# A change to a kernel

A Trainium2 kernel in raw Bass. Each change is traced through the code before it is run; then its result is given, and at the end why.

## The inputs

From the reference program:

~~~python
D_MODEL = 1024
BATCH = 1
SEQ = 256
DEPTH = 1
DEC_BATCH = 1
DEC_SEQ = 256
PAST_LEN = 128
GRID_W = 64
NA_HEADS = 8
NA_HEAD_DIM = 64
NA_WIDTH = NA_HEADS * NA_HEAD_DIM
NA_ROWS = 8
NA_COLS = 16
NA_KEY_COLS = 2 * NA_COLS
SG_WIDTH = 512
SG_GROUPS = 4
SG_GROUP_DIM = SG_WIDTH // SG_GROUPS
SG_CHUNK = 128
CV_WIDTH = 512
CV_KERNEL = 31
IN_WIDTH = 3 * NA_WIDTH + 2 * SG_WIDTH + 2 * CV_WIDTH
SPLIT_POINTS = (NA_WIDTH, 2 * NA_WIDTH, 3 * NA_WIDTH, 3 * NA_WIDTH + SG_WIDTH,
                3 * NA_WIDTH + 2 * SG_WIDTH, 3 * NA_WIDTH + 2 * SG_WIDTH + CV_WIDTH)
N_BRANCH = 3
N_EXPERTS = 16
N_GROUPS = 4
EXPERTS_PER_GROUP = N_EXPERTS // N_GROUPS
TOP_K = 2
EXPERT_FF = 512
ALPHA = (2 * DEPTH) ** 0.25
BETA = (8 * DEPTH) ** -0.25
LN_EPS = 1e-5
NEG_INF = -1e30
kernel_name = "hybrid_na_sgmlp_conv_moe_encoder"
~~~

The reference program's inputs, by name, type and shape:

~~~text
x_prompt: float32 [1, 256, 1024]
x_sample: float32 [1, 256, 1024]
emb_ln_g: float32 [1024]
emb_ln_b: float32 [1024]
w_in: float32 [1, 1024, 3584]
b_in: float32 [1, 3584]
w_gate: float32 [1, 1024, 3072]
b_gate: float32 [1, 3072]
rpb: float32 [1, 8, 15, 31]
w_a_o: float32 [1, 512, 1024]
sg_ln_g: float32 [1, 512]
sg_ln_b: float32 [1, 512]
w_s: float32 [1, 4, 128, 128]
b_s: float32 [1, 4, 128]
w_b_o: float32 [1, 512, 1024]
conv_w: float32 [1, 31, 512]
conv_b: float32 [1, 512]
cv_ln_g: float32 [1, 512]
cv_ln_b: float32 [1, 512]
w_c_o: float32 [1, 512, 1024]
w_o: float32 [1, 1024, 1024]
b_o: float32 [1, 1024]
ln1_g: float32 [1, 1024]
ln1_b: float32 [1, 1024]
w_router: float32 [1024, 16]
b_router: float32 [16]
w_e1: float32 [1, 16, 1024, 512]
w_e3: float32 [1, 16, 1024, 512]
w_e2: float32 [1, 16, 512, 1024]
ln2_g: float32 [1, 1024]
ln2_b: float32 [1, 1024]
~~~

## The kernel

This version passes the check below. Parts that the changes do not touch are left out, as marked.

~~~python
from contextlib import ExitStack
import concourse.bass as bass
from concourse import mybir
P = 128
F32 = mybir.dt.float32
F32R = mybir.dt.float32r
I32 = mybir.dt.int32
ALU = mybir.AluOpType
ACT = mybir.ActivationFunctionType
AX = mybir.AxisListType
D = 1024
DC = D // P
T = 512
TT = T // P
SEQ = 256
W = 512
WC = W // P
GRID = 64
ROWS = SEQ // GRID
QCOLS = 16
KCOLS = 32
WINDOW = (0, 8, 24, 32)
PATTERN = (0, 1, 1, 2)
SHIFT = (0, -8, -16)
TAPS = 31
HALO = TAPS // 2
EXPERTS = 16
SLOTS = 128
FF = 512
ALPHA = 2.0 ** 0.25
EPS = 1e-5
QSCALE = 64 ** -0.5
RAW = 6
MORE = 6
SPLIT = 3
UNIT = 1024
C_IDENT, C_BEFORE, C_IOTA, C_ONES = 0, 128, 256, 384
C_TOKEN = 512
C_HIGHER = 516
C_MASK = 532
C_ALL = C_MASK + 3 * KCOLS
V_IN, V_GATE, V_CONVB, V_CVG, V_CVB, V_EMBG, V_EMBB, V_ALL = 0, 28, 52, 56, 60, 64, 72, 80
U_GLU, U_V, U_VSG, U_QK, U_USG = 0, 8, 12, 16, 24
U_MERGE = 28
U_WO = U_MERGE + 36
U_MOE = U_WO + 8
U_OVER = U_MOE + 12 * EXPERTS
class Banks:
    def __init__(self):
        self.used, self.full, self.at = [0] * 8, [0] * 8, {}
    def use(self, name, bank, unit=None):
        self.loop(1, 0, [(name, bank, unit)])
    def loop(self, times, units, uses):
        used, full = list(self.used), list(self.full)
        for name, bank, unit in uses:
            self.at[name] = [bank, used[bank], full[bank], unit, units]
            used[bank] += 1
            full[bank] += unit is None
        for name, bank, _ in uses:
            self.at[name] += [used[bank] - self.used[bank], full[bank] - self.full[bank]]
        self.used = [a + (b - a) * times for a, b in zip(self.used, used)]
        self.full = [a + (b - a) * times for a, b in zip(self.full, full)]
def plan_banks():
    b = Banks()
    b.use("vectors", 6)
    for c in range(DC):
        b.use(("x0T", c), c)
    b.use("w_s", 3)
# ... lines 69 to 94 left out
    for n in range(2):
        for t in range(TT):
            b.use(("mixed", n, t), 4 * n + t, U_WO + 4 * n + 3)
    for t in range(TT):
        for h in range(2):
# ... lines 100 to 105 left out
def encoder_layer(nc, A, out_prompt, out_sample):
    banks = plan_banks()
    ctx = ExitStack()
    m_used, m_full = list(banks.used), list(banks.full)
    def sem(name):
        return ctx.enter_context(nc.semaphore(name))
    x0_dram = nc.dram_tensor("x0_scratch", (T, D), F32).ap()
    v_dram = nc.dram_tensor("v_scratch", (T, W), F32).ap()
    rpb_dram = nc.dram_tensor("rpb_scratch", (QCOLS, A["rpb"].shape[1] * A["rpb"].shape[2] * A["rpb"].shape[3]),
                              F32).ap()
    x1_dram = nc.dram_tensor("x1_scratch", (T, D), F32).ap()
    y_dram = nc.dram_tensor("y_scratch", (2 * T, D), F32).ap()
    def sb(stack, name, shape, dt=F32):
        return stack.enter_context(nc.sbuf_tensor(name, [P] + shape, dt))
    raw = sb(ctx, "raw", [RAW, UNIT])
    w_hi = sb(ctx, "w_hi", [SPLIT, UNIT], F32R)
    w_lo = sb(ctx, "w_lo", [SPLIT, UNIT], F32R)
    const = sb(ctx, "const", [C_ALL])
    vec = sb(ctx, "vec", [V_ALL])
    conv_col = sb(ctx, "conv_col", [TAPS, WC])
    stats = sb(ctx, "stats", [TT, 2, 6])
    mv = sb(ctx, "mv", [TT, 2])
    rstd = sb(ctx, "rstd", [TT])
    var_eps = sb(ctx, "var_eps", [TT])
    minus_half = sb(ctx, "minus_half", [TT])
    mu_rstd = sb(ctx, "mu_rstd", [TT])
    overflow = sb(ctx, "overflow", [1], I32)
    neg_max = sb(ctx, "neg_max", [2, 4])
    exp_sum = sb(ctx, "exp_sum", [2, 4])
    exp_inv = sb(ctx, "exp_inv", [2, 4])
    ident = const[:, C_IDENT:C_IDENT + P]
    before = const[:, C_BEFORE:C_BEFORE + P]
    iota = const[:, C_IOTA:C_IOTA + P]
    ones = const[:, C_ONES:C_ONES + P]
    token = const[:, C_TOKEN:C_TOKEN + TT]
    mix = ExitStack()
    xT_hi = sb(mix, "xT_hi", [DC, T], F32R)
    xT_lo = sb(mix, "xT_lo", [DC, T], F32R)
    branch_hi = [sb(mix, f"branch{n}_hi", [WC, T], F32R) for n in range(2)]
    branch_lo = [sb(mix, f"branch{n}_lo", [WC, T], F32R) for n in range(2)]
    conv_in = sb(mix, "conv_in", [WC, 2, SEQ + 2 * HALO])
    conv = sb(mix, "conv", [WC, T])
    early = ExitStack()
    qT = sb(early, "qT", [WC, T])
    kT = sb(early, "kT", [WC, T])
    v_win = sb(early, "v_win", [2, 4, W])
    bias = sb(early, "bias", [WC, 4, P])
    probs = sb(early, "probs", [2, W])
    probsT = sb(early, "probsT", [W])
    vs = sb(early, "vs", [TT, W])
    w_sT = sb(early, "w_sT", [4, P])
    b_s = sb(early, "b_s", [4, P])
    sg_g = sb(early, "sg_g", [W])
    sg_b = sb(early, "sg_b", [W])
    bv = sb(early, "bv", [W])
    bvs = sb(early, "bvs", [W])
    tmp = sb(early, "tmp", [2, W])
    conv_odd = sb(early, "conv_odd", [W])
    early.close()
    first = ExitStack()
    x_in = sb(first, "x_in", [TT, D])
    rows_v = sb(first, "rows_v", [P])
    rows_c = sb(first, "rows_c", [P])
    w_s = sb(first, "w_s_in", [4, P])
    first.close()
    late = ExitStack()
    branch_hi.append(sb(late, "branch2_hi", [WC, T], F32R))
    branch_lo.append(sb(late, "branch2_lo", [WC, T], F32R))
    mT_hi = sb(late, "mT_hi", [DC, T], F32R)
    mT_lo = sb(late, "mT_lo", [DC, T], F32R)
    gate = sb(late, "gate", [2, 3, T])
    part = sb(late, "part", [2, T])
    merged = sb(late, "merged", [2, T])
    late.close()
    mix.close()
    x1 = sb(ctx, "x1", [TT, D])
    ln1_g = sb(ctx, "ln1_g", [D])
    ln1_b = sb(ctx, "ln1_b", [D])
    b_o = sb(ctx, "b_o", [D])
    residual = ExitStack()
    emb_g = sb(residual, "emb_g", [D])
    emb_b = sb(residual, "emb_b", [D])
    residual.close()
    moe = ExitStack()
    ln2_g = sb(moe, "ln2_g", [D])
    ln2_b = sb(moe, "ln2_b", [D])
    tail = ExitStack()
    y_in = sb(tail, "y_in", [TT, 2, D])
    tail.close()
    raw_more = sb(moe, "raw_more", [MORE, UNIT])
    w_router = sb(moe, "w_router_in", [DC, EXPERTS])
    b_router = sb(moe, "b_router_in", [EXPERTS])
    scoresT = sb(moe, "scoresT", [T])
    r_s = sb(moe, "r_s", [TT, 4, 4])
    r_sb = sb(moe, "r_sb", [TT, 4, 4])
    r_ge = sb(moe, "r_ge", [TT, 4, 4])
    r_rank = sb(moe, "r_rank", [TT, 4, 4])
    r_sel = sb(moe, "r_sel", [TT + 1, 4, 4])
    r_tmp = sb(moe, "r_tmp", [TT, 4, 4])
    r_kth = sb(moe, "r_kth", [TT, 4, 4])
    g_sum = sb(moe, "g_sum", [TT, 4])
    g_ge = sb(moe, "g_ge", [TT, 4])
    g_rank = sb(moe, "g_rank", [TT, 4])
    w_sum = sb(moe, "w_sum", [TT])
    w_inv = sb(moe, "w_inv", [TT])
    position = sb(moe, "position", [TT, EXPERTS])
    info = sb(moe, "info", [TT, EXPERTS, 4])
    most = sb(moe, "most", [1])
    onehot = sb(moe, "onehot", [2, TT, SLOTS])
    slot_token = sb(moe, "slot_token", [2], I32)
    slot_row = sb(moe, "slot_row", [2], I32)
    slot_gate = sb(moe, "slot_gate", [2])
    slot_none = sb(moe, "slot_none", [1])
    xg = sb(moe, "xg", [2, D])
    xgT_hi = sb(moe, "xgT_hi", [2, DC, SLOTS], F32R)
    xgT_lo = sb(moe, "xgT_lo", [2, DC, SLOTS], F32R)
    h_silu = sb(moe, "h_silu", [FF])
    h = sb(moe, "h", [FF])
    hT_hi = sb(moe, "hT_hi", [4, SLOTS], F32R)
    hT_lo = sb(moe, "hT_lo", [4, SLOTS], F32R)
    y = sb(moe, "y", [2, D])
    routing = ExitStack()
    x1T = sb(routing, "x1T", [DC, T])
    routing.close()
    psum = [ctx.enter_context(nc.psum_tensor(f"bank{b}", [P, 512], F32)) for b in range(8)]
    const_loaded = sem("const_loaded")
    rows_loaded = sem("rows_loaded")
    x_loaded = [sem(f"x_loaded{t}") for t in range(TT)]
    early_loaded = sem("early_loaded")
    rpb_copied = sem("rpb_copied")
    bias_loaded = sem("bias_loaded")
    raw_loaded = [sem(f"raw_loaded{s}") for s in range(RAW + MORE)]
    hi_cast = sem("hi_cast")
    lo_cast = sem("lo_cast")
    unit_used = sem("unit_used")
    psum_full = [sem(f"psum_full{b}") for b in range(8)]
    psum_free = [sem(f"psum_free{b}") for b in range(8)]
    dve_step = sem("dve_step")
    pool_step = sem("pool_step")
    pool_go = sem("pool_go")
    halo_zero = sem("halo_zero")
    var_ready = sem("var_ready")
    rstd_ready = sem("rstd_ready")
    x0_normal = sem("x0_normal")
    x0T_full = sem("x0T_full")
    x0_stored = sem("x0_stored")
    x0T_hi_done = sem("x0T_hi_done")
    product_ready = sem("product_ready")
    pool_conv = sem("pool_conv")
    v_stored = sem("v_stored")
    v_windows = sem("v_windows")
    bias_ready = sem("bias_ready")
    max_ready = sem("max_ready")
# ... lines 259 to 283 left out
    scaled = sem("scaled")
    x1_ready = [sem(f"x1_ready{t}") for t in range(TT)]
    x1_stored = sem("x1_stored")
    scores_turned = sem("scores_turned")
    selected = sem("selected")
# ... lines 289 to 300 left out
    out_ready = sem("out_ready")
    out_stored = sem("out_stored")
    def nth(j, per=0, i=None):
        return j if i is None or not per else i * per + j
    def bank(name):
        return psum[banks.at[name][0]]
    def filled(name, i=None):
        b, _, full, unit, units, _, more = banks.at[name]
        if unit is None:
            return psum_full[b], nth(full + 1, more, i)
        return unit_used, nth(unit + 1, units, i)
    def empty(name, i=None):
        b, used, _, _, _, more, _ = banks.at[name]
        return psum_free[b], nth(used, more, i)
    def drained(name, i=None):
        b, used, _, _, _, more, _ = banks.at[name]
        return psum_free[b], nth(used + 1, more, i)
    def frees(name):
        return psum_free[banks.at[name][0]]
    def fills(name):
        return psum_full[banks.at[name][0]]
    def raw_slot(j):
        if j < U_MOE:
            return raw[:, j % RAW, :]
        s = (j - U_MOE) % (RAW + MORE)
        return raw_more[:, s, :] if s < MORE else raw[:, s - MORE, :]
    def raw_there(j, per=0, i=None):
        if j < U_MOE:
            return raw_loaded[j % RAW], nth(16 * (j // RAW + 1), 16 * per // RAW, i)
        s, turn = (j - U_MOE) % (RAW + MORE), (j - U_MOE) // (RAW + MORE) + 1
        if s < MORE:
            return raw_loaded[RAW + s], nth(16 * turn, 16 * per // (RAW + MORE), i)
        return raw_loaded[s - MORE], nth(16 * (turn + U_MOE // RAW), 16 * per // (RAW + MORE), i)
    def m_filled(b, n):
        return psum_full[b], n + (m_full[b] + 1)
    def m_empty(b, n):
        return psum_free[b], n + m_used[b]
    def m_drained(b, n):
        return psum_free[b], n + (m_used[b] + 1)
    def tokens_of(t):
        return slice(t * P, (t + 1) * P)
    def grid(row, seq, col, cols):
        return row[:, seq * SEQ:(seq + 1) * SEQ].rearrange("p (r c) -> p r c", c=GRID)[:, :, col:col + cols]
    products = {WC - 1: probs, WC - 2: tmp}
    def added(c, k):
        return k if c == WC - 1 else TAPS - 1 + k
    squares = (bvs[:], sg_g[:], sg_b[:], conv_odd[:])
    conv_vare, conv_rstd, conv_newton = bvs[:], sg_g[:], sg_b[:]
    def column(at):
        return vec[:, at:at + 1]
    def unit_of(tile, j, cols):
        return tile[:, j % SPLIT, :].rearrange("p (c n) -> p c n", n=cols)
    def attended_out(g, h2, rows):
        return bank(("attended", g))[rows, :].rearrange(
            "p (j q) -> p j q", j=4)[:, :, 64 * h2:64 * h2 + 64].rearrange("p j (r c) -> p j r c", r=ROWS)
    def attended_in(tile, g, rows):
        seq = g % 2
        return tile[rows, g // 2, seq * SEQ:(seq + 1) * SEQ].rearrange("p (r j c) -> p j r c", r=ROWS, j=4)
    w_in = A["w_in"][0].rearrange("(c p) n -> p c n", p=P)
    w_gate = A["w_gate"][0].rearrange("(c p) n -> p c n", p=P)
    w_branch = [A[n][0].rearrange("(c p) n -> p c n", p=P) for n in ("w_a_o", "w_b_o", "w_c_o")]
    w_o = A["w_o"][0].rearrange("(c p) n -> p c n", p=P)
    w_e1 = A["w_e1"][0].rearrange("e (c p) n -> p e c n", p=P)
    w_e3 = A["w_e3"][0].rearrange("e (c p) n -> p e c n", p=P)
    w_e2 = A["w_e2"][0].rearrange("e (c p) n -> p e c n", p=P)
    in_chunk = {}
    for c in range(WC):
        in_chunk |= {U_GLU + 2 * c: 20 + c, U_GLU + 2 * c + 1: 24 + c,
                     U_QK + 2 * c: c, U_QK + 2 * c + 1: 4 + c, U_USG + c: 12 + c}
    block = ctx.enter_context(nc.Block())
    @block.sync
    def _(sp):
        def load(j, source, n, per=0, i=None):
            if RAW <= j < U_MOE:
                sp.wait_ge(lo_cast, nth(j - RAW + 1, per, i))
            if j >= U_MOE + MORE or (j >= U_MOE and i is not None):
                sp.wait_ge(lo_cast, nth(j - RAW - MORE + 1, per, i))
            sp.dma_start(raw_slot(j).rearrange("p (c n) -> p c n", n=n), source).then_inc(
                raw_there(j)[0], 16)
        for t in range(TT):
            x = (A["x_prompt"], A["x_sample"])[t // 2][0]
            sp.dma_start(x_in[:, t, :], x[tokens_of(t % 2), :]).then_inc(x_loaded[t], 16)
        copy, heads, table_row = rpb_dram.shape[1], A["rpb"].shape[2] * A["rpb"].shape[3], A["rpb"].shape[3]
        def load_bias(h2, hp, qr):
            for pat, j in ((0, 0), (1, 1), (2, 3)):
                at = (2 * hp + h2) * heads + (7 - qr) * table_row + 15 + SHIFT[pat]
                source = bass.AP(tensor=rpb_dram.tensor, offset=rpb_dram.offset + at,
                                 ap=[[copy - 1, QCOLS], [table_row, ROWS], [1, KCOLS]])
                rows = slice(64 * h2 + QCOLS * qr, 64 * h2 + QCOLS * (qr + 1))
                sp.dma_start(bias[rows, hp, j, :].rearrange("p (r c) -> p r c", r=ROWS), source).then_inc(
                    bias_loaded, 16)
        sp.wait_ge(rows_loaded, 16 * 9)
        for u in range(U_MERGE):
            if u == 6:
                for t in range(TT):
                    sp.wait_ge(x0_normal, t + 1)
                    sp.dma_start(x0_dram[tokens_of(t), :], x_in[:, t, :]).then_inc(x0_stored, 16)
                sp.wait_ge(x0_stored, 16 * TT)
                sp.wait_ge(*drained("w_s"))
# ... lines 400 to 403 left out
            if u == 17:
                for t in range(TT):
                    sp.wait_ge(*drained(("v", t)))
                    sp.dma_start(v_dram[tokens_of(t), :], vs[:, t, :]).then_inc(v_stored, 16)
            if u in (18, 19):
                seq = u - 18
# ... lines 410 to 417 left out
            else:
                k, col = (u - U_V, 1024) if u < U_VSG else (u - U_VSG, 2048)
                load(u, w_in[:, 2 * k:2 * k + 2, col:col + W], W)
        with sp.Fori(0, 2) as i:
            for r in range(2):
                u = U_MERGE + 9 * r
                for d in range(2):
                    for n in range(3):
                        load(u, w_gate[:, :, bass.ds(i * 512 + (n * D + (2 * r + d) * P), P)], P, 18, i)
                        u += 1
                for n in range(3):
                    load(u, w_branch[n][:, :, bass.ds(i * 512 + 2 * r * P, 2 * P)], 2 * P, 18, i)
                    u += 1
        for n in range(2):
            for k in range(4):
                load(U_WO + 4 * n + k, w_o[:, 2 * k:2 * k + 2, n * 512:(n + 1) * 512], 512)
        def load_expert(kind, j, e, per=0, i=None):
            for k in range(4):
                if kind == 2:
                    source = w_e2[:, e, 2 * (k % 2):2 * (k % 2) + 2, (k // 2) * 512:(k // 2 + 1) * 512]
                else:
                    source = (w_e1 if kind == 1 else w_e3)[:, e, 2 * k:2 * k + 2, :]
                if i is not None:
                    source = source.rearrange("p e c n -> p (e c) n")
                load(j + k, source, 512, per, i)
        sp.wait_ge(unit_used, U_WO)
        load_expert(1, U_MOE, 0)
        load_expert(3, U_MOE + 4, 0)
        load_expert(1, U_MOE + 8, 1)
        for t in range(TT):
            sp.wait_ge(x1_ready[t], 1)
            sp.dma_start(x1_dram[tokens_of(t), :], x1[:, t, :]).then_inc(x1_stored, 16)
        with sp.Fori(0, 7) as i:
            for q in range(2):
                j = U_MOE + 12 + 12 * q
                load_expert(2, j, bass.ds(i * 2 + q, 1), 24, i)
                load_expert(3, j + 4, bass.ds(i * 2 + (q + 1), 1), 24, i)
                if q == 0:
                    load_expert(1, j + 8, bass.ds(i * 2 + 2, 1), 24, i)
                else:
                    load_expert(1, j + 8, bass.ds(i * 2 + 3, 1), 24, i)
        j = U_MOE + 12 + 12 * 14
        load_expert(2, j, 14)
        load_expert(3, j + 4, 15)
        load_expert(2, j + 8, 15)
        sp.wait_ge(flag_ready, 1)
        with sp.register("over_sp") as reg:
            sp.reg_load(reg, overflow[0:1, 0:1])
            with sp.If(sp.snap(reg) > 0):
                with sp.Fori(0, EXPERTS) as e:
                    for b in range(3):
                        j = U_OVER + 12 * b
                        load_expert(1, j, bass.ds(e, 1), 36, e)
                        load_expert(3, j + 4, bass.ds(e, 1), 36, e)
                        load_expert(2, j + 8, bass.ds(e, 1), 36, e)
                sp.nop()
            with sp.Else():
                sp.nop()
        sp.wait_ge(all_stored, 1)
        for t in range(TT):
            for k in range(2):
                sp.dma_start(y_in[:, t, k, :], y_dram[k * T + t * P:k * T + (t + 1) * P, :]).then_inc(
                    y_loaded[t], 16)
        for t in range(TT):
            sp.wait_ge(out_ready, t + 1)
            o = (out_prompt, out_sample)[t // 2][0]
            sp.dma_start(o[tokens_of(t % 2), :], x1[:, t, :]).then_inc(out_stored, 16)
        sp.wait_ge(out_stored, 16 * TT)
    @block.scalar
    def _(act):
        act.dma_start(const[:], A["consts"]).then_inc(const_loaded, 16)
        for at, n, a in ((V_IN, 28, "b_in"), (V_GATE, 24, "b_gate"), (V_CONVB, 4, "conv_b"),
                         (V_CVG, 4, "cv_ln_g"), (V_CVB, 4, "cv_ln_b")):
            act.dma_start(rows_v[at:at + n, :], A[a][0].rearrange("(r c) -> r c", c=P)).then_inc(rows_loaded, 16)
        for at, a in ((V_EMBG, "emb_ln_g"), (V_EMBB, "emb_ln_b")):
            act.dma_start(rows_v[at:at + DC, :], A[a].rearrange("(r c) -> r c", c=P)).then_inc(rows_loaded, 16)
        act.dma_start(rows_c[0:TAPS * WC, :], A["conv_w"][0].rearrange("t (c p) -> (t c) p", p=P)).then_inc(
            rows_loaded, 16)
        act.dma_start(w_s[:], A["w_s"][0].rearrange("g t s -> t g s")).then_inc(rows_loaded, 16)
        def cast_hi(j, per=0, i=None):
            act.wait_ge(*raw_there(j, per, i))
            if j >= SPLIT:
                act.wait_ge(unit_used, nth(j - SPLIT + 1, per, i))
            act.copy(w_hi[:, j % SPLIT, :], raw_slot(j)).then_inc(hi_cast, 1)
        for t in range(TT):
# ... lines 503 to 506 left out
        act.wait_ge(*drained("vectors"))
        for c in range(DC + 1):
            if c < DC:
                if c >= WC:
                    act.wait_ge(*drained(("x0T", c - WC)))
# ... lines 512 to 520 left out
        def glu(c):
            if c:
                act.wait_ge(*drained(("glu_a", c - 1)))
            act.wait_ge(*filled(("glu_g", c)))
            act.activation(tmp[:, 0, :], bank(("glu_g", c))[:], ACT.Sigmoid,
                           bias=column(V_IN + 24 + c)).then_inc(frees(("glu_g", c)), 1)
        def keys(c):
            act.wait_ge(*filled(("k", c)))
            act.activation(kT[:, c, :], bank(("k", c))[:], ACT.Identity,
                           bias=column(V_IN + 4 + c)).then_inc(frees(("k", c)), 1)
        def queries(c):
            act.wait_ge(*filled(("q", c)))
            for s in range(2):
                tokens = slice(s * SEQ, (s + 1) * SEQ)
                o = act.activation(qT[:, c, tokens].rearrange("p (j r c) -> p r j c", j=4, r=ROWS),
                                   bank(("q", c))[:, tokens].rearrange("p (r j c) -> p r j c", j=4, r=ROWS),
                                   ACT.Identity, bias=column(V_IN + c))
            o.then_inc(frees(("q", c)), 1)
        def exp_rows(g):
            act.wait_ge(max_ready, g + 1)
            for j in range(4):
                key = probs[:, g % 2, j * P:(j + 1) * P]
                o = act.activation(key, key, ACT.Exp, bias=neg_max[:, g % 2, j:j + 1],
                                   accum_out=exp_sum[:, g % 2, j:j + 1])
            o.then_inc(exp_done, 1)
        def copy_probsT(g):
            act.wait_ge(*filled(("probsT", g)))
            if g:
                act.wait_ge(*filled(("attended", g - 1)))
            act.copy(probsT[:], bank(("probsT", g))[:]).then_inc(frees(("probsT", g)), 1)
        def split_attended(g):
            act.wait_ge(*filled(("attended", g)))
            for h2 in range(2):
                rows = slice(64 * h2, 64 * h2 + 64)
                o = act.copy(attended_in(branch_hi[0], g, rows), attended_out(g, h2, rows))
            o.then_inc(attn_hi, 1)
        def product(c, k):
            if k == 0:
                act.wait_ge(*drained(("glu_a", c)))
            if k >= 3:
                act.wait_ge(pool_conv, added(c, k - 2))
            out = (products[c][:, k % 2, :] if k else conv[:, c, :]).rearrange("p (s t) -> p s t", s=2)
            act.activation(out, conv_in[:, c, :, k:k + SEQ], ACT.Identity, scale=conv_col[:, k, c:c + 1],
                           bias=column(V_CONVB + c) if k == 0 else 0.0).then_inc(product_ready, 1)
        def gated_chunk_hi(c):
            act.wait_ge(gated, c + 1)
            act.copy(branch_hi[1][:, c, :], tmp[:, c % 2, :]).then_inc(gated_hi, 1)
# ... lines 568 to 616 left out
        with act.Fori(0, 2) as i:
            for r in range(2):
                u = U_MERGE + 9 * r
                for d in range(2):
                    for n in range(3):
# ... lines 622 to 628 left out
                        act.activation(gate[:, d, n, :], bank(name)[:], ACT.Sigmoid,
                                       bias=vec[:, bass.ds(i * 4 + (V_GATE + n * DC + 2 * r + d), 1)]).then_inc(
                            frees(name), 1)
                        u += 1
# ... lines 633 to 653 left out
        def split_xg(n, q):
            for half in range(2):
                act.wait_ge(*m_filled(M_XT + half, n))
                act.copy(xgT_hi[:, q, 4 * half:4 * half + 4, :],
                         psum[M_XT + half][:].rearrange("p (c n) -> p c n", c=4)).then_inc(xg_hi, 1)
        def silu(unit, n, h_before=None):
            act.wait_ge(unit_used, unit + 1)
            if h_before is not None:
                act.wait_ge(*m_drained(M_H3, h_before))
            act.activation(h_silu[:], psum[M_H1][:], ACT.Silu).then_inc(psum_free[M_H1], 1)
        def split_hT(n):
            act.wait_ge(*m_filled(M_HT, n))
            act.copy(hT_hi[:].rearrange("p c n -> p (c n)"), psum[M_HT][:]).then_inc(hT_hi_done, 1)
        def scale_y(unit, n, q, half):
            act.wait_ge(unit_used, unit + 1)
            act.wait_ge(*m_drained(M_INFO, n))
            act.activation(y[:, q, half * 512:(half + 1) * 512], psum[M_Y + half][:], ACT.Copy,
                           scale=slot_gate[:, q:q + 1]).then_inc(psum_free[M_Y + half], 1)
        def expert(n, q, j, per=0, i=None):
# ... lines 673 to 729 left out
    def _(dve):
        steps = [0, 0, None]
        def step(k=1):
            steps[0] += k
            return steps[0] if steps[2] is None else steps[2] * steps[1] + steps[0]
        def cast_lo(j, per=0, i=None):
            dve.wait_ge(hi_cast, nth(j + 1, per, i))
            dve.tensor_tensor(w_lo[:, j % SPLIT, :], raw_slot(j), w_hi[:, j % SPLIT, :].bitcast(F32),
                              ALU.subtract).then_inc(lo_cast, 1)
        def row_stats(x, t):
            halves = x.shape[-1] // 512
            for k in range(halves):
                dve.bn_stats(stats[:, t, k, :], x[:, k * 512:(k + 1) * 512]).then_inc(dve_step, 1)
            dve.wait_ge(dve_step, step(halves))
            dve.bn_aggr(mv[:, t, :], stats[:, t, 0:halves, :].rearrange("p k s -> p (k s)")).then_inc(dve_step, 1)
            dve.wait_ge(dve_step, step())
            return dve.tensor_scalar(var_eps[:, t:t + 1], mv[:, t, 1:2], EPS, None, ALU.add)
        def normalise(x, t, g, b):
            dve.tensor_scalar(x, x, mv[:, t, 0:1], rstd[:, t:t + 1], ALU.subtract, ALU.mult).then_inc(dve_step, 1)
            dve.wait_ge(dve_step, step())
            dve.tensor_tensor(x, x, g, ALU.mult).then_inc(dve_step, 1)
            dve.wait_ge(dve_step, step())
            return dve.tensor_tensor(x, x, b, ALU.add)
# ... lines 753 to 795 left out
        def glu(c):
            dve.wait_ge(*filled(("glu_a", c)))
            dve.wait_ge(*drained(("glu_g", c)))
            if c == 0:
                dve.wait_ge(halo_zero, 1)
            dve.scalar_tensor_tensor(
                out=conv_in[:, c, :, HALO:HALO + SEQ], in0=bank(("glu_a", c))[:].rearrange("p (s t) -> p s t", s=2),
                scalar=column(V_IN + 20 + c), in1=tmp[:, 0, :].rearrange("p (s t) -> p s t", s=2),
                op0=ALU.add, op1=ALU.mult).then_inc(frees(("glu_a", c)), 1)
# ... lines 805 to 820 left out
        def divide_probs(g):
            dve.wait_ge(exp_done, g + 1)
            dve.reciprocal(exp_inv[:, g % 2, :], exp_sum[:, g % 2, :]).then_inc(dve_step, 1)
            dve.wait_ge(dve_step, step())
            row = probs[:, g % 2, :].rearrange("p (j k) -> p j k", j=4)
            dve.tensor_tensor(row, row, exp_inv[:, g % 2, :].unsqueeze(2).to_broadcast([P, 4, P]),
                              ALU.mult).then_inc(probs_ready, 1)
        def split_attended(g):
            dve.wait_ge(attn_hi, g + 1)
            for h2 in range(2):
                rows = slice(64 * h2, 64 * h2 + 64)
                o = dve.tensor_tensor(attended_in(branch_lo[0], g, rows), attended_out(g, h2, rows),
                                      attended_in(branch_hi[0], g, rows).bitcast(F32), ALU.subtract)
            o.then_inc(frees(("attended", g)), 1)
        def gated_chunk_lo(c):
            dve.wait_ge(gated_hi, c + 1)
            dve.tensor_tensor(branch_lo[1][:, c, :], tmp[:, c % 2, :], branch_hi[1][:, c, :].bitcast(F32),
                              ALU.subtract).then_inc(gated_lo, 1)
# ... lines 839 to 959 left out
        for u in range(U_WO, U_MOE):
            cast_lo(u + 2)
            if u == U_WO + 2:
# ... lines 963 to 970 left out
                for t in range(TT):
                    dve.tensor_tensor(x1[:, t, :], x1[:, t, :], b_o[:], ALU.add).then_inc(dve_step, 1)
                step(TT)
            if u in (U_WO + 3, U_MOE - 1):
# ... lines 975 to 992 left out
        for t in range(TT):
            dve.wait_ge(normalised, t + 1)
            dve.tensor_tensor(x1[:, t, :], x1[:, t, :], ln1_g[:], ALU.mult).then_inc(scaled, 1)
            if t % 2:
                dve.wait_ge(scaled, t + 1)
                dve.tensor_tensor(x1[:, t, :], x1[:, t, :], ln1_b[:], ALU.add).then_inc(x1_ready[t], 1)
        def tt(out, a, b, op):
            dve.tensor_tensor(out, a, b, op).then_inc(dve_step, 1)
            dve.wait_ge(dve_step, step())
        def ranks(rank, ge, value):
            for d in range(1, 4):
                k = 4 - d
                tt(ge[..., 0:k], value[..., 0:k], value[..., d:4], ALU.is_ge)
                tt(rank[..., d:4], rank[..., d:4], ge[..., 0:k], ALU.add)
                tt(rank[..., 0:k], rank[..., 0:k], ge[..., 0:k], ALU.subtract)
        def per_tile(row16):
            return row16.rearrange("p (g e) -> p g e", g=4).unsqueeze(1).to_broadcast([P, TT, 4, 4])
# ... lines 1010 to 1061 left out
        def make_onehot(e, q, b=0):
            slot = position[:, :, e if isinstance(e, int) else bass.ds(e, 1)]
            slot = slot.unsqueeze(2) if isinstance(e, int) else slot
            dve.scalar_tensor_tensor(out=onehot[:, q], in0=slot.to_broadcast([P, TT, SLOTS]), scalar=float(b * SLOTS),
                                     in1=iota.unsqueeze(1).to_broadcast([P, TT, SLOTS]),
                                     op0=ALU.subtract, op1=ALU.is_equal).then_inc(onehot_ready, 1)
        def slot_tokens(n, q, gathers):
            dve.wait_ge(*m_filled(M_INFO, n))
            if gathers is not None:
                dve.wait_ge(gathered[q], gathers * 16)
            dve.tensor_copy(slot_token[:, q:q + 1], psum[M_INFO][:, 0:1]).then_inc(token_ready, 1)
        def slot_rows(n, q, scatters):
            dve.wait_ge(*m_filled(M_INFO, n))
            if scatters is not None:
                dve.wait_ge(y_stored[q], scatters * 16)
            dve.tensor_scalar(slot_none[:], psum[M_INFO][:, 1:2], 0.0, 65536.0, ALU.is_equal, ALU.mult).then_inc(
                dve_step, 1)
            dve.wait_ge(dve_step, step())
            dve.scalar_tensor_tensor(out=slot_row[:, q:q + 1], in0=slot_none[:], scalar=-1.0,
                                     in1=psum[M_INFO][:, 1:2], op0=ALU.add, op1=ALU.add)
            dve.tensor_copy(slot_gate[:, q:q + 1], psum[M_INFO][:, 2:3]).then_inc(psum_free[M_INFO], 1)
        def split_xg(n, q):
            for half in range(2):
                dve.wait_ge(xg_hi, n * 2 + (half + 1))
                part_of = (slice(None), q, slice(4 * half, 4 * half + 4))
                dve.tensor_tensor(xgT_lo[part_of], psum[M_XT + half][:].rearrange("p (c n) -> p c n", c=4),
                                  xgT_hi[part_of].bitcast(F32), ALU.subtract).then_inc(psum_free[M_XT + half], 1)
        def gate_h(unit, n):
            dve.wait_ge(unit_used, unit + 1)
            dve.wait_ge(*m_drained(M_H1, n))
            dve.tensor_tensor(h[:], h_silu[:], psum[M_H3][:], ALU.mult).then_inc(psum_free[M_H3], 1)
        def split_hT(n):
            dve.wait_ge(hT_hi_done, n + 1)
            dve.tensor_tensor(hT_lo[:].rearrange("p c n -> p (c n)"), psum[M_HT][:],
                              hT_hi[:].rearrange("p c n -> p (c n)").bitcast(F32),
                              ALU.subtract).then_inc(psum_free[M_HT], 1)
# ... lines 1098 to 1105 left out
        def pair(j, per=0, i=None):
# ... lines 1107 to 1165 left out
        for t in range(TT + 2):
# ... lines 1167 to 1179 left out
            if t >= 2:
                dve.wait_ge(scaled, TT + t - 1)
                dve.tensor_tensor(x1[:, t - 2, :], x1[:, t - 2, :], ln2_b[:], ALU.add).then_inc(out_ready, 1)
    @block.gpsimd
    def _(pool):
# ... lines 1185 to 1189 left out
        def root(n, t):
            pool.wait_ge(var_ready, (0, 2 * TT, 3 * TT)[n] + t + 1)
            pool.tensor_tensor(rstd[:, t:t + 1], var_eps[:, t:t + 1], minus_half[:, t:t + 1], ALU.pow).then_inc(
                pool_step, 1)
            pool.wait_ge(pool_step, n * TT + t + 2)
            pool.tensor_scalar(mu_rstd[:, t:t + 1], mv[:, t, 0:1], rstd[:, t:t + 1], -1.0, ALU.mult,
                               ALU.mult).then_inc(rstd_ready, 1)
# ... lines 1197 to 1207 left out
        for c in (WC - 1, WC - 2):
            for k in range(1, TAPS):
# ... lines 1210 to 1215 left out
                pool.tensor_tensor(conv[:, c, :], conv[:, c, :], products[c][:, k % 2, :], ALU.add).then_inc(
                    pool_conv, 1)
        pool.wait_ge(unit_used, U_WO - 3)
        for t in range(TT):
            pool.dma_start(x1[:, t, :], x0_dram[tokens_of(t), :]).then_inc(x0_reloaded, 16)
        pool.dma_start(b_o[:], A["b_o"][0].partition_broadcast(P)).then_inc(residual_loaded, 16)
        pool.dma_start(emb_g[:], A["emb_ln_g"].partition_broadcast(P)).then_inc(residual_loaded, 16)
        pool.wait_ge(unit_used, U_WO)
        pool.dma_start(emb_b[:], A["emb_ln_b"].partition_broadcast(P)).then_inc(residual_loaded, 16)
        pool.wait_ge(unit_used, U_WO + 3)
        for dst, a in ((ln1_g, A["ln1_g"][0]), (ln1_b, A["ln1_b"][0]), (b_router, A["b_router"])):
            pool.dma_start(dst[:], a.partition_broadcast(P)).then_inc(late_loaded, 16)
# ... lines 1228 to 1230 left out
        for t in range(0, TT, 2):
            pool.wait_ge(scaled, t + 1)
            pool.tensor_tensor(x1[:, t, :], x1[:, t, :], ln1_b[:], ALU.add).then_inc(x1_ready[t], 1)
        def gather(n, q):
            pool.wait_ge(token_ready, n + 1)
            pool.sem_inc(pool_go, 1)
            pool.indirect_dma_start(out=xg[:, q, :], out_offset=None, in_=x1_dram,
                                    in_offset=bass.IndirectOffsetOnAxis(ap=slot_token[:, q:q + 1], axis=0)).then_inc(
                gathered[q], 16)
        def scatter(n, q):
            for half in range(2):
                pool.wait_ge(*m_drained(M_Y + half, n))
                pool.sem_inc(pool_go, 1)
            pool.wait_ge(*m_drained(M_INFO, n))
            pool.sem_inc(pool_go, 1)
            pool.indirect_dma_start(out=y_dram, out_offset=bass.IndirectOffsetOnAxis(ap=slot_row[:, q:q + 1], axis=0),
                                    in_=y[:, q, :], in_offset=None, bounds_check=2 * T - 1,
                                    oob_is_err=False).then_inc(y_stored[q], 16)
        pool.wait_ge(x1_stored, 16 * TT)
        gather(0, 0)
        gather(1, 1)
# ... lines 1252 to 1259 left out
        for t in range(TT):
            pool.tensor_scalar(x1[:, t, :], x1[:, t, :], ALPHA, None, ALU.mult).then_inc(x1_scaled, 1)
        scatter(14, 0)
        scatter(15, 1)
# ... lines 1264 to 1278 left out
        for t in range(TT + 1):
            if t < TT:
                root(2, t)
            if t:
                pool.wait_ge(normalised, TT + t)
                pool.tensor_tensor(x1[:, t - 1, :], x1[:, t - 1, :], ln2_g[:], ALU.mult).then_inc(scaled, 1)
    @block.tensor
    def _(pe):
        def open_bank(name, i=None):
            if banks.at[name][1]:
                pe.wait_ge(*empty(name, i))
        def turn(name, tile, n=4):
            open_bank(name)
            for k in range(n):
                o = pe.transpose(bank(name)[:, k * P:(k + 1) * P], tile(k), ident)
            o.then_inc(fills(name), 1)
        def three(out, hi_l, lo_l, hi_r, lo_r, start, stop):
            pe.matmul(out, hi_l, hi_r, start=start, stop=False)
            pe.matmul(out, hi_l, lo_r, start=False, stop=False)
            return pe.matmul(out, lo_l, hi_r, start=False, stop=stop)
        def features(j, outs, x_hi, x_lo, per=0, i=None, chunk_there=None):
            pe.wait_ge(lo_cast, nth(j + 1, per, i))
            hi, lo = unit_of(w_hi, j, len(outs) * P), unit_of(w_lo, j, len(outs) * P)
            chunks = UNIT // (len(outs) * P)
            for d, name in enumerate(outs):
                open_bank(name, i)
                cols = slice(d * P, (d + 1) * P)
                for c in range(chunks):
                    if chunk_there is not None:
                        pe.wait_ge(*chunk_there(c))
                    o = three(bank(name)[:], hi[:, c, cols], lo[:, c, cols], x_hi[:, c, :], x_lo[:, c, :],
                              c == 0, c == chunks - 1)
            o.then_inc(unit_used, 1)
        def tokens(j, k, last, outs, x_hi, x_lo, choose, per=0, i=None):
            pe.wait_ge(lo_cast, nth(j + 1, per, i))
            hi, lo = unit_of(w_hi, j, 512), unit_of(w_lo, j, 512)
            for t, out in enumerate(outs):
                for c in range(2):
                    o = three(out, choose(x_hi[:, 2 * k + c, :], t), choose(x_lo[:, 2 * k + c, :], t), hi[:, c, :],
                              lo[:, c, :], k == 0 and c == 0, last and c == 1)
            o.then_inc(unit_used, 1)
        def scores(g):
            hp, seq = g // 2, g % 2
            open_bank(("scores", g))
            pe.wait_ge(*drained(("q", hp)))
            pe.wait_ge(*drained(("k", hp)))
            for h2 in range(2):
                rows = slice(64 * h2, 64 * h2 + 64)
                for j in range(4):
                    o = pe.matmul(bank(("scores", g))[rows, j * P:(j + 1) * P],
                                  qT[rows, hp, seq * SEQ + 64 * j:seq * SEQ + 64 * (j + 1)],
                                  grid(kT[rows, hp, :], seq, WINDOW[j], KCOLS), start=True, stop=True)
            o.then_inc(fills(("scores", g)), 1)
        def attend(g):
            hp, seq = g // 2, g % 2
            open_bank(("attended", g))
            pe.wait_ge(*drained(("probsT", g)))
            for j in range(4):
                o = pe.matmul(bank(("attended", g))[:, j * P:(j + 1) * P], v_win[:, seq, j, hp * P:(hp + 1) * P],
                              probsT[:, j * P:(j + 1) * P], start=True, stop=True)
            o.then_inc(fills(("attended", g)), 1)
        def in_row(x, t):
            return x[:, tokens_of(t)]
# ... lines 1342 to 1431 left out
        for t in range(TT + 1):
            if t < TT:
                pe.wait_ge(x1_ready[t], 1)
                for half in range(2):
                    turn(("x1T", t, half), lambda k: x1[:, t, (4 * half + k) * P:(4 * half + k + 1) * P])
            if t:
                for half in range(2):
                    pe.wait_ge(*drained(("x1T", t - 1, half)))
                for c in range(DC):
                    o = pe.matmul(bank("router")[0:EXPERTS, tokens_of(t - 1)], w_router[:, c, :],
# ... lines 1442 to 1457 left out
        def slots(n, e, q):
            pe.wait_ge(onehot_ready, n + 1)
            pe.wait_ge(*m_empty(M_INFO, n))
            for t in range(TT):
                row = info[:, t, e, :] if isinstance(e, int) else info[:, t, bass.ds(e, 1), :].rearrange(
                    "p e k -> p (e k)")
                o = pe.matmul(psum[M_INFO][:, 0:4], onehot[:, q, t, :], row, start=t == 0, stop=t == TT - 1)
            o.then_inc(psum_full[M_INFO], 1)
        def turn_xg(n, q, gathers):
            pe.wait_ge(gathered[q], gathers * 16 + 16)
            for half in range(2):
                pe.wait_ge(*m_empty(M_XT + half, n))
                for k in range(4):
                    c = 4 * half + k
                    o = pe.transpose(psum[M_XT + half][:, k * P:(k + 1) * P], xg[:, q, c * P:(c + 1) * P], ident)
                o.then_inc(psum_full[M_XT + half], 1)
        def hidden(b, n, q, j, k, per=0, i=None):
            if k == 0:
                pe.wait_ge(*m_empty(b, n))
                for half in range(2):
                    pe.wait_ge(*m_drained(M_XT + half, n))
            tokens(j, k, k == 3, [psum[b][:]], xgT_hi[:, q], xgT_lo[:, q], lambda x, t: x, per, i)
        def turn_h(n):
            pe.wait_ge(*m_empty(M_HT, n))
            pe.wait_ge(*m_drained(M_H3, n))
            for k in range(4):
                o = pe.transpose(psum[M_HT][:, k * P:(k + 1) * P], h[:, k * P:(k + 1) * P], ident)
            o.then_inc(psum_full[M_HT], 1)
        def output(n, j, k, per=0, i=None):
            if k == 0:
                pe.wait_ge(*m_drained(M_HT, n))
            if k % 2 == 0:
                pe.wait_ge(*m_empty(M_Y + k // 2, n))
            tokens(j, k % 2, k % 2 == 1, [psum[M_Y + k // 2][:]], hT_hi, hT_lo, lambda x, t: x, per, i)
# ... lines 1492 to 1551 left out
_INS = ["x_prompt", "x_sample", "emb_ln_g", "emb_ln_b", "w_in", "b_in", "w_gate", "b_gate", "rpb", "w_a_o",
# ... lines 1553 to 1571 left out
def kernel(**inputs):
# ... lines 1573 to 1578 left out
    for name in _INS + ["consts"]:
        a = constants() if name == "consts" else _np.ascontiguousarray(inputs[name])
        arrays[f"in_{name}_dram"] = a
        args[name] = nc.dram_tensor(f"in_{name}_dram", a.shape, _mybir.dt.from_np(a.dtype), kind="ExternalInput").ap()
    outs = [nc.dram_tensor(f"out_{i}_dram", (1, SEQ, D), F32, kind="ExternalOutput").ap() for i in range(2)]
# ... lines 1584 to 1587 left out
~~~

## The check

Each version is built for the chip and then run in the instruction-level simulator with its race detector on. The run must end, and the outputs must be finite and agree with the reference within bounds. A version can fail by a data race, a semaphore race, a deadlock, NaN or inf, wrong values, a read of memory that it has not written, or a refusal by the build. The simulator fills memory that was never written with NaN and refuses most reads of bytes that still belong to an earlier tile.

## Change 1, to the kernel above

~~~diff
--- before.py
+++ after.py
@@ -32,6 +32,7 @@
 QSCALE = 64 ** -0.5
 RAW = 6
 MORE = 6
+RING = RAW + 3 * MORE
 SPLIT = 3
 UNIT = 1024
 C_IDENT, C_BEFORE, C_IOTA, C_ONES = 0, 128, 256, 384
@@ -179,14 +180,15 @@
     late.close()
     mix.close()
     x1 = sb(ctx, "x1", [TT, D])
-    ln1_g = sb(ctx, "ln1_g", [D])
-    ln1_b = sb(ctx, "ln1_b", [D])
-    b_o = sb(ctx, "b_o", [D])
     residual = ExitStack()
+    ln1_g = sb(residual, "ln1_g", [D])
+    ln1_b = sb(residual, "ln1_b", [D])
+    b_o = sb(residual, "b_o", [D])
     emb_g = sb(residual, "emb_g", [D])
     emb_b = sb(residual, "emb_b", [D])
     residual.close()
     moe = ExitStack()
+    raw_rows = sb(moe, "raw_rows", [MORE, UNIT])
     ln2_g = sb(moe, "ln2_g", [D])
     ln2_b = sb(moe, "ln2_b", [D])
     tail = ExitStack()
@@ -217,6 +219,9 @@
     slot_gate = sb(moe, "slot_gate", [2])
     slot_none = sb(moe, "slot_none", [1])
     xg = sb(moe, "xg", [2, D])
+    routing = ExitStack()
+    x1T = sb(routing, "x1T", [DC, T])
+    routing.close()
     xgT_hi = sb(moe, "xgT_hi", [2, DC, SLOTS], F32R)
     xgT_lo = sb(moe, "xgT_lo", [2, DC, SLOTS], F32R)
     h_silu = sb(moe, "h_silu", [FF])
@@ -224,9 +229,7 @@
     hT_hi = sb(moe, "hT_hi", [4, SLOTS], F32R)
     hT_lo = sb(moe, "hT_lo", [4, SLOTS], F32R)
     y = sb(moe, "y", [2, D])
-    routing = ExitStack()
-    x1T = sb(routing, "x1T", [DC, T])
-    routing.close()
+    raw_late = sb(moe, "raw_late", [MORE, UNIT])
     psum = [ctx.enter_context(nc.psum_tensor(f"bank{b}", [P, 512], F32)) for b in range(8)]
     const_loaded = sem("const_loaded")
     rows_loaded = sem("rows_loaded")
@@ -234,7 +237,7 @@
     early_loaded = sem("early_loaded")
     rpb_copied = sem("rpb_copied")
     bias_loaded = sem("bias_loaded")
-    raw_loaded = [sem(f"raw_loaded{s}") for s in range(RAW + MORE)]
+    raw_loaded = [sem(f"raw_loaded{s}") for s in range(RING)]
     hi_cast = sem("hi_cast")
     lo_cast = sem("lo_cast")
     unit_used = sem("unit_used")
@@ -319,18 +322,24 @@
         return psum_free[banks.at[name][0]]
     def fills(name):
         return psum_full[banks.at[name][0]]
+    def ring_slot(j):
+        return (j - U_MOE) % RING if j < U_OVER else (j - U_OVER) % (RING // 2)
     def raw_slot(j):
         if j < U_MOE:
             return raw[:, j % RAW, :]
-        s = (j - U_MOE) % (RAW + MORE)
-        return raw_more[:, s, :] if s < MORE else raw[:, s - MORE, :]
+        s = ring_slot(j)
+        return (raw_more, raw, raw_late, raw_rows)[s // MORE][:, s % MORE, :]
     def raw_there(j, per=0, i=None):
         if j < U_MOE:
             return raw_loaded[j % RAW], nth(16 * (j // RAW + 1), 16 * per // RAW, i)
-        s, turn = (j - U_MOE) % (RAW + MORE), (j - U_MOE) // (RAW + MORE) + 1
-        if s < MORE:
-            return raw_loaded[RAW + s], nth(16 * turn, 16 * per // (RAW + MORE), i)
-        return raw_loaded[s - MORE], nth(16 * (turn + U_MOE // RAW), 16 * per // (RAW + MORE), i)
+        s = ring_slot(j)
+        before = U_MOE // RAW if s // MORE == 1 else 0
+        if j < U_OVER:
+            turn, ring = (j - U_MOE) // RING, RING
+        else:
+            turn, ring = (U_OVER - U_MOE) // RING + (j - U_OVER) // (RING // 2), RING // 2
+        at = s % MORE if s // MORE == 1 else RAW + (s if s < MORE else s - RAW)
+        return raw_loaded[at], nth(16 * (before + turn + 1), 16 * per // ring, i)
     def m_filled(b, n):
         return psum_full[b], n + (m_full[b] + 1)
     def m_empty(b, n):
@@ -373,8 +382,18 @@
         def load(j, source, n, per=0, i=None):
             if RAW <= j < U_MOE:
                 sp.wait_ge(lo_cast, nth(j - RAW + 1, per, i))
-            if j >= U_MOE + MORE or (j >= U_MOE and i is not None):
+            if U_MOE + MORE <= j < U_MOE + 2 * MORE or j >= U_OVER:
                 sp.wait_ge(lo_cast, nth(j - RAW - MORE + 1, per, i))
+            elif j >= U_MOE + RING:
+                sp.wait_ge(lo_cast, nth(j - RING + 1, per, i))
+            elif j == U_MOE:
+                sp.wait_ge(unit_used, U_WO)
+            elif j == U_MOE + 2 * MORE:
+                sp.wait_ge(unit_used, U_WO + 4)
+            elif j == U_MOE + 3 * MORE:
+                for t in range(TT):
+                    sp.wait_ge(x1_ready[t], 1)
+                    sp.dma_start(x1_dram[tokens_of(t), :], x1[:, t, :]).then_inc(x1_stored, 16)
             sp.dma_start(raw_slot(j).rearrange("p (c n) -> p c n", n=n), source).then_inc(
                 raw_there(j)[0], 16)
         for t in range(TT):
@@ -440,26 +459,25 @@
                 if i is not None:
                     source = source.rearrange("p e c n -> p (e c) n")
                 load(j + k, source, 512, per, i)
-        sp.wait_ge(unit_used, U_WO)
         load_expert(1, U_MOE, 0)
         load_expert(3, U_MOE + 4, 0)
         load_expert(1, U_MOE + 8, 1)
-        for t in range(TT):
-            sp.wait_ge(x1_ready[t], 1)
-            sp.dma_start(x1_dram[tokens_of(t), :], x1[:, t, :]).then_inc(x1_stored, 16)
-        with sp.Fori(0, 7) as i:
+        load_expert(2, U_MOE + 12, 0)
+        load_expert(3, U_MOE + 16, 1)
+        load_expert(1, U_MOE + 20, 2)
+        with sp.Fori(0, 6) as i:
             for q in range(2):
-                j = U_MOE + 12 + 12 * q
-                load_expert(2, j, bass.ds(i * 2 + q, 1), 24, i)
-                load_expert(3, j + 4, bass.ds(i * 2 + (q + 1), 1), 24, i)
-                if q == 0:
-                    load_expert(1, j + 8, bass.ds(i * 2 + 2, 1), 24, i)
-                else:
-                    load_expert(1, j + 8, bass.ds(i * 2 + 3, 1), 24, i)
-        j = U_MOE + 12 + 12 * 14
-        load_expert(2, j, 14)
-        load_expert(3, j + 4, 15)
-        load_expert(2, j + 8, 15)
+                j = U_MOE + 24 + 12 * q
+                load_expert(2, j, bass.ds(i * 2 + (q + 1), 1), 24, i)
+                load_expert(3, j + 4, bass.ds(i * 2 + (q + 2), 1), 24, i)
+                load_expert(1, j + 8, bass.ds(i * 2 + (q + 3), 1), 24, i)
+        j = U_MOE + 24 + 12 * 12
+        load_expert(2, j, 13)
+        load_expert(3, j + 4, 14)
+        load_expert(1, j + 8, 15)
+        load_expert(2, j + 12, 14)
+        load_expert(3, j + 16, 15)
+        load_expert(2, j + 20, 15)
         sp.wait_ge(flag_ready, 1)
         with sp.register("over_sp") as reg:
             sp.reg_load(reg, overflow[0:1, 0:1])
~~~

### Trace

1. The diff in order, without judgement.
- `RING = RAW + 3 * MORE` = 24 is added.
- `ln1_g`, `ln1_b` and `b_o` move from `ctx` into `residual`.
- `raw_rows` (24 KiB) becomes the first tensor of `moe`.
- `x1T` moves ahead of `xgT_hi`.
- `raw_late` (24 KiB) follows `y`.
- `raw_loaded` grows to 24 semaphores.
- `ring_slot`, `raw_slot` and `raw_there` are rewritten for 24 slots, with 12 past `U_OVER`.
- `load` gets new guards, including the x1 store at `j == U_MOE + 3 * MORE`.
- The SP expert schedule becomes 24 units, then 6 trips, then 24 units.

2. Unit numbers: U_MERGE = 28, U_WO = 64, U_MOE = 72, U_OVER = 264. The SP order is experts 1(0), 3(0), 1(1), 2(0), 3(1), 1(2), then trips with 2(2i+q+1), 3(2i+q+2), 1(2i+q+3). Trip 0 starts with 2(1), 3(2), 1(3). Trip 5, q=1 gives 2(12), 3(13), 1(14). The tail starts with 2(13), 3(14), 1(15). The count is 24 + 144 + 24 = 192 = 264 - 72, the same sequence as the old schedule.

3. Do slots and semaphore counts agree? j=72..77 use `raw_more`, 78..83 `raw`, 84..89 `raw_late`, 90..95 `raw_rows`. For s=0, `at` is 6; for s=6, 0; for s=12, 12; for s=23, 23. All are distinct. For `raw`, `before` = 72 // 6 = 12 earlier loads, so j=78 targets 16*13 = 208. With per=24 the step is 16, one more load per trip. Past 264 the turn is 192 // 24 = 8 plus the local turn, and 16*36//12 = 48 per expert is three loads per slot. The counts close.

4. Reuse guards. j=78 waits for `lo_cast` 67, so unit 66, the last user of `raw` slot 0, is cast. j=83 waits for 72. j=96 waits for 73, which is unit 72 in the same slot. j=264 waits for 253, while its slot was last held by unit 240. Because `cast_lo` itself waits on `hi_cast`, a lo cast covers both readers. This part is ordered.

5. Addresses in bytes from the start of `mix`, whose region is reused after `mix.close()`. xT_hi and xT_lo take 0..32768, branch_hi[0..1] 32768..49152 and branch_lo[0..1] 49152..65536. conv_in is 4*2*286*4 = 9152, to 74688. conv runs to 82880. In `late`, the two branch2 tensors run to 99264, mT_hi to 115648, mT_lo to 132032, gate to 144320, part to 148416 and merged to 152512.

6. The new layout on the same origin: x1 to 16384, raw_rows to 40960, ln2 to 49152, raw_more to 73728, w_router to 74240, b_router to 74304, scoresT to 76352. The r_ tensors (1856) run to 78208, the g_ tensors to 78400, w_sum and w_inv to 78432, position to 78688, info to 79712. Then come most, onehot (4096) and the slot scalars, reaching about 83.9 thousand. xg ends near 92.1 thousand, xgT near 108.5, h_silu to hT_lo near 116.7, y near 124.9, raw_late near 149.4. Small padding moves these by a few hundred bytes at most. With about 52 KiB below `mix`, the top is near 198 KiB, against the roughly 208 KiB usable by the Trainium skill's SBUF page.

7. Is `raw_rows` written too early? It covers the five residual rows, xT_lo and branch_hi[0]. At j=90 SP waits for every `x1_ready[t]`. That is incremented by the `ln1_b` addition, which follows the `ln1_g` multiplication, itself downstream of the b_o and emb arithmetic. The rows are dead by then, and their readers do not need the later loads, so no cycle arises.

8. Does `raw_more` hit live data? It now lies over branch_lo and conv_in. j=72 keeps `sp.wait_ge(unit_used, U_WO)`: all 36 merge units have finished, hence the branches and the convolution feeding them. This closes for `raw_more`.

9. Does `x1T` collide with `xgT_hi` and `xgT_lo`? Router matmuls read it on PE ahead of `turn_xg`; `split_xg` waits for the bank fills made by those later transposes, and MATMULs complete in program order by the TensorE page. The lo half follows `xg_hi`. Ordered.

10. `raw_late` remains. Its first load is guarded by `elif j == U_MOE + 2 * MORE: sp.wait_ge(unit_used, U_WO + 4)`, or 68. Slot 0 starts near 124.9 thousand, inside mT_lo (115648..132032), about 9.2 thousand bytes into it. With 2048 bytes a chunk, slots 0 and 1 cover part of chunk 4 and chunks 5, 6 and 7. Gate, part and merged above it belong to the merge, already past.

11. Who still reads mT_lo after 68 units? The output projection has units 64..71: SP loads `w_o[:, 2 * k:2 * k + 2, n * 512:(n + 1) * 512]` for n=0, then n=1, and `plan_banks` places `("mixed", n, t)` at `U_WO + 4 * n + 3`. `tokens` reads `x_hi[:, 2 * k + c, :]` and `x_lo[:, 2 * k + c, :]`. The projection's call lies in lines left out, but this unit plan makes each output half pass over all eight chunks. Unit 70 (n=1, k=2) reads chunks 4 and 5; unit 71 reads 6 and 7. A count of 68 finishes only the first half.

12. Does another wait on SP close it? The strongest is j=83, `lo_cast` 72. The lo cast of unit 71 needs its hi cast, and `cast_hi` waits for `unit_used` 71 - 3 + 1 = 69. So unit 68 is also done, but units 69, 70 and 71 may be waiting or running. DVE's `cast_lo(u + 2)` reaches unit 71 at u = 69, before the u = 71 step that drains the second half. The waits on `x1_ready` come only at j=90, after j=84..89 have been issued.

13. So j=84 may write `raw_late` slot 0 while unit 70 or 71 has yet to read the same mT_lo bytes. Sharing the SP queue with earlier loads adds no order against PE. Lines left out on PE cannot add a wait on SP, whose waits before j=84 are all printed.

14. Remaining places: `b_router` now lies over the conv tail, but its DMA waits for `unit_used` U_WO + 3, after the branch was consumed. The overflow ring uses only `raw_more` and `raw`. No second fault is visible.

15. Forecast: the premature `raw_late` load is an unordered DMA write against TensorE reads of `mT_lo`. It is met first, at the change from projection to experts, before any wrong number can reach an output. The race detector is expected to report it as a data race; space and ring arithmetic look sound.

Verdict before the run: it fails with a data race (chance of passing: 7 in 100).

### Result

The version failed with a data race.

~~~text
RaceCondition: Single-core race (core 0)
WRITE(raw_late) without proper synchronization with prior op READ(mT_lo) which is PE instruction #1885, but this WRITE is only synchronized with PE instructions through #1846. The current op is SDMA packets on HWDGE queue of SP (qSPDynamicHW) engines 0,1,2,3,4,5,6,7,8,9,10,11,12,13,14,15 (#200 on engine 0).
Prior Instruction I-5960 :  PE Matmult out=[dt.float32@bank6_set:[[512, 128], [1, 512]]] in=[dt.float32r@w_hi_set+1024:[[3072, 128], [1, 512]], dt.float32r@mT_lo_set+2304:[[4096, 128], [1, 128]]] start_tensor_calc=False stop_tensor_calc=False tile_size=(128, 128) tile_position=(0, 0) 
Current Instruction I-397 :  SP DMACopy wait:S[unit_used]>=68 out=[dt.float32@raw_late_set:[[6144, 128], [512, 2], [1, 512]]] in=[dt.float32@in_w_e2_dram_set:[[1024, 128], [131072, 2], [1, 512]]] queue=qSPDynamicHW mode=Copy oob_is_err=True cce_op=AluOpType.bypass single_packet=False ant_dge_precooked=True  update:S[raw_loaded12]+=16
  F
~~~

## Trying a fix

Steps 10 to 13 found this: I-397 is `raw_late` slot 0's load behind `unit_used` 68; I-5960 is unit 70's matmul, since `mT_lo` 2304 is chunk 4, t=2, in bank 6. Slot 1 reaches unit 71's chunks, so a repair must await all 72 units.

~~~diff
--- before.py
+++ after.py
@@ -390,5 +390,5 @@
                 sp.wait_ge(unit_used, U_WO)
             elif j == U_MOE + 2 * MORE:
-                sp.wait_ge(unit_used, U_WO + 4)
+                sp.wait_ge(unit_used, U_MOE)
             elif j == U_MOE + 3 * MORE:
                 for t in range(TT):
~~~

`U_MOE` is 72, so the first `raw_late` load follows unit 71, the last reader of `mT_lo`; later slots follow on SP. Units through 71 need only loads SP has already issued, so no cycle is expected. Counts and addresses stay unchanged. The remaining risk is an overlap hidden by the first fault, in `raw_rows`, the moved `x1T` or `y_in`, whose guards partly lie in left-out lines; the printed ones hold, so passing is likely. Chance of passing: 86 in 100.

The patched version passed the check.

The pass confirms the cure in the simulator; the patched version was not run on a chip. All 24 slots stay. Given up is loading units 84 to 89 while projection units 69 to 71 run, although slots 2 to 5 lie above `mT_lo`: the wait at j=83 already implies that unit 68 is done, and j=90 waits for `x1_ready` in either version. The try says "a repair must await all 72 units"; that holds only for this layout, as placing `raw_late` over bytes already dead would do too. The forecast's hidden overlap did not appear.

## Why change 1 failed

The deciding rule comes from the code and the message: a write to reused bytes must be ordered after every earlier access to them. Before change 1 there was no `raw_late`; expert loads went only to `raw` and to `raw_more`, which then lay over bytes of `branch_hi` and `branch_lo`, dead after `sp.wait_ge(unit_used, U_WO)`. The Trainium skill's architecture page calls unsynchronised access a real hazard, so a chip could multiply overwritten values; this was not run on one.

The trace in hindsight. The forecast was right. Steps 10 to 12 decided it: overlap, a guard of 68, and a strongest earlier wait reaching only unit 68.

Step 14 is false where `b_router` "now lies over the conv tail". Recounted, it occupies 74240..74304, inside `conv_in` (65536..74688); `conv` starts at 74688. Step 13 is false where it says that SP's waits before j=84 "are all printed": lines 400 to 403 and 410 to 417 of the SP stream are left out. They belong to the loads below `U_MERGE`, and the message confirms that no wait there covers unit 70.

Step 11 rested on the left-out projection call and on the `plan_banks` unit numbers; the bank and the offset in the message bear it out for unit 70. No second fault was named, and none showed: in the patched version the rings, the counts and the other overlays pass the check in the simulator.

To carry over. When a prefetch buffer reuses a closed tensor's bytes, compute the byte overlap and find the last accesses to it on every engine. Then check that the waits ahead of the load, followed through the engines that signal them, cover those accesses, not only the first half of the consuming loop.
